# A change to a kernel

A Trainium2 kernel in Tile. Each change is traced through the code before it is run; then its result is given, and at the end why.

## The inputs

From the reference program:

~~~python
D_MODEL = 1024
BATCH = 1
SEQ = 256
DEPTH = 2
GRID_W = 64
CTX_LEN = 256
SSM_GROUP_CH = 16
SSM_GROUPS = 16
SSM_WIDTH = SSM_GROUPS * SSM_GROUP_CH
SSM_STATE = 64
DT_MIN = 0.001
DT_MAX = 0.1
FNET_GROUPS = 4
FNET_GROUP_CH = 64
FNET_WIDTH = FNET_GROUPS * FNET_GROUP_CH
NA_HEADS = 8
NA_HEAD_DIM = 64
NA_WIDTH = NA_HEADS * NA_HEAD_DIM
WIN_ROWS = 8
WIN_COLS = 16
ROPE_THETA = 10000.0
N_BRANCH = 3
D_FF = 2816
N_MOD = 9
LN_EPS = 1e-6
DN_ALPHA = (2 * DEPTH) ** 0.25
DN_BETA = (8 * DEPTH) ** -0.25
COL_SSM = 0
COL_K = COL_SSM + SSM_WIDTH
COL_V = COL_K + NA_WIDTH
COL_CTX_END = COL_V + NA_WIDTH
COL_FNET = COL_CTX_END
COL_Q = COL_FNET + FNET_WIDTH
COL_GATE = COL_Q + NA_WIDTH
W_IN = COL_GATE + N_BRANCH * D_MODEL
kernel_name = 'hybrid_s5_fnet_natten_macaron_deepnorm'
~~~

The reference program's inputs, by name, type and shape:

~~~text
x: float32 [1, 256, 1024]
c: float32 [1, 1024]
ctx: float32 [1, 256, 1024]
c_ctx: float32 [1024]
w_mod: float32 [2, 1024, 9216]
b_mod: float32 [2, 9216]
ln_g: float32 [2, 3, 1024]
ln_b: float32 [2, 3, 1024]
ffn_w_gate: float32 [2, 2, 1024, 2816]
ffn_w_up: float32 [2, 2, 1024, 2816]
ffn_w_down: float32 [2, 2, 2816, 1024]
w_in: float32 [2, 1024, 5120]
ssm_log_dt: float32 [2, 2, 16]
ssm_a_re: float32 [2, 2, 16, 64]
ssm_a_im: float32 [2, 2, 16, 64]
ssm_b_re: float32 [2, 2, 16, 64, 16]
ssm_b_im: float32 [2, 2, 16, 64, 16]
ssm_c_re: float32 [2, 2, 16, 16, 64]
ssm_c_im: float32 [2, 2, 16, 16, 64]
ssm_d: float32 [2, 256]
ssm_w_glu: float32 [2, 256, 256]
ssm_b_glu: float32 [2, 256]
na_rpb: float32 [2, 8, 15, 31]
w_br_ssm: float32 [2, 256, 1024]
w_br_fnet: float32 [2, 256, 1024]
w_br_na: float32 [2, 512, 1024]
w_out: float32 [2, 1024, 1024]
~~~

## The kernel

This version passes the check below. Parts that the changes do not touch are left out, as marked.

~~~python
from contextlib import ExitStack
import numpy as np
import concourse.bass as bass
import concourse.tile as tile
from concourse import mybir
from concourse.masks import make_identity
F32 = mybir.dt.float32
F32R = mybir.dt.float32r
I32 = mybir.dt.int32
AF = mybir.ActivationFunctionType
OP = mybir.AluOpType
D = 1024
DFF = 2816
NFF = DFF // 128
DEPTH = 2
KT = 8
LN_EPS = 1e-6
ALPHA = (2 * DEPTH) ** 0.25
TT_S = {0: 0, 1: 0, 2: 1, 3: 1}
Z_PR, Z_PI, Z_T, Z_F, Z_RHO, ZN = 0, 36, 72, 200, 208, 212
S_C, S_T, S_R, SN = 512, 1088, 1600, 1604
class Kernel:
    def __init__(self, tc, ctx, I, out):
        self.tc, self.nc, self.I, self.out = tc, tc.nc, I, out
        E = ctx.enter_context
        P = lambda **k: E(tc.tile_pool(**k))
        self.const = P(name="const", bufs=1)
        self.wraw = P(name="wraw", bufs=4)
        self.whl = P(name="whl", bufs=4)
        self.sm = P(name="sm", bufs=6)
        self.dram = P(name="dram", bufs=1, space=bass.MemoryType.DRAM)
    def early(self):
        return self.tc.high_priority(offset=self.tc.cur_priority - self.mark)
    def pool(self, es, name, side="left"):
        return es.enter_context(self.tc.tile_pool(name=name, bufs=1, reuse_waits="tile", side=side))
    def psum(self, es, **n):
        for k, b in n.items():
            setattr(self, "ps" + k, es.enter_context(self.tc.tile_pool(
                name="ps" + k, bufs=b, space=bass.MemoryType.PSUM, reuse_waits="tile",
                side="right" if k == "g" else "left")))
    def chunk(self, ap, n=2048, pool=None, bufs=None):
# ... lines 42 to 44 left out
        for o in range(0, n, 1024):
            m = min(1024, n - o)
            raw = self.wraw.tile([128, 1024], F32, name="raw", tag="raw")
            nc.sync.dma_start(raw[:, :m], ap[:, o:o + m])
            hi = pool.tile([128, 1024], F32R, name="whi", tag="whi", bufs=bufs)
            lo = pool.tile([128, 1024], F32R, name="wlo", tag="wlo", bufs=bufs)
            nc.scalar.copy(hi[:, :m], raw[:, :m])
            self.nlo += 1
            e = nc.gpsimd if self.pool_lo and self.nlo % self.pool_lo == 0 else nc.vector
            e.tensor_sub(lo[:, :m], raw[:, :m], hi[:, :m].bitcast(F32))
            res.append((hi, lo))
        return res
    def mm3(self, ps, a, b, start, stop):
        mm = self.nc.tensor.matmul
        mm(ps, a[0], b[0], start=start, stop=False)
        mm(ps, a[0], b[1], start=False, stop=False)
        mm(ps, a[1], b[0], start=False, stop=stop)
    def setup(self, pool):
        nc, I, C = self.nc, self.I, self.const
        self.h = C.tile([128, 4, D], F32, name="h")
        self.ident = C.tile([128, 128], F32, name="ident")
        make_identity(nc, self.ident)
        self.mhalf = C.tile([128, 1], F32, name="mhalf")
        nc.vector.memset(self.mhalf, -0.5)
        self.gates = {}
        cr = pool.tile([128, KT, 32], F32, name="cr")
        nc.sync.dma_start(cr, I["cT"])
        self.cT = C.tile([128, KT, 32], F32, name="cTs")
        nc.scalar.activation(self.cT, cr, AF.Silu)
        self.cb = C.tile([128, 2, D], F32, name="cb")
        self.bmT = C.tile([128, DEPTH, 72], F32, name="bmT")
        nc.sync.dma_start(self.bmT, I["b_modT"])
        self.modT = C.tile([128, 48, 2], F32, name="modT", bufs=2)
        self.modT = {0: self.modT}
        self.uhi = C.tile([128, KT, 512], F32R, name="uhi")
        self.ulo = C.tile([128, KT, 512], F32R, name="ulo")
# ... lines 81 to 85 left out
    def mod_chunk(self, l, n, pool=None, tag="d"):
        nc, I = self.nc, self.I
        if l not in self.modT:
            self.modT[l] = self.const.tile([128, 48, 2], F32, name="modT", tag="modT", bufs=2)
        psum = getattr(self, "ps" + tag)
        ps = psum.tile([128, 512], F32, name="pm", tag=tag)
        for r in range(2):
            src = I["w_mod"][l, n, r].rearrange("p q c -> p (q c)")
            if pool:
                w = pool.tile([128, 4, 512], F32, name="wm", tag="wm", bufs=4)
                nc.sync.dma_start(w.rearrange("p q c -> p (q c)"), src)
                w = [w[:, q] for q in range(4)]
            else:
                w = []
                for o in (0, 1024):
                    raw = self.wraw.tile([128, 1024], F32, name="raw", tag="raw")
                    nc.sync.dma_start(raw, src[:, o:o + 1024])
                    w += [raw[:, :512], raw[:, 512:]]
            for q in range(4):
                nc.tensor.matmul(ps[32 * q:32 * q + 32], self.cT[:, 4 * r + q], w[q], start=r == 0, stop=r == 1,
                                 tile_position=(0, 32 * q))
            if r == 0:
                yield
        sb = self.sm.tile([128, 512], F32, name="msb", tag="msb", bufs=1)
        nc.scalar.copy(sb, ps)
        yield
        pt = psum.tile([128, 4, 128], F32, name="pmt", tag=tag)
        for j in range(4):
            nc.tensor.transpose(pt[:, j], sb[:, 128 * j:128 * j + 128], self.ident)
        res = self.sm.tile([128, 2, 4], F32, name="mred", tag="mred", bufs=2)
        nc.vector.tensor_reduce(res, pt.rearrange("p j (q r) -> p r j q", q=4)[:, 0:2],
                                axis=mybir.AxisListType.X, op=OP.add)
        self.mod_out(l, n, res, psum, tag)
    def mod_out(self, l, n, res, psum, tag):
# ... lines 120 to 122 left out
        if i % 3 != 2:
            slot = 8 * (i - i // 3) + 4 * half
            V.scalar_tensor_tensor(self.modT[l][:, slot:slot + 4].rearrange("p b s -> p s b"), res,
                                   1.0 if i % 3 == 1 else 0.0, bias, op0=OP.add, op1=OP.add)
            return
        V.tensor_add(res, res, bias)
        pt = psum.tile([8, 128], F32, name="pgt", tag=tag)
        nc.tensor.transpose(pt, res.rearrange("p s b -> p (s b)"), self.ident)
        row = self.sm.tile([8, 128], F32, name="grw", tag="grw", bufs=1)
        V.tensor_scalar(row, pt, 1.0 if i == 5 else 0.5, None, op0=OP.mult)
        if (l, i) not in self.gdram:
            self.gdram[l, i] = self.dram.tile([2, D], F32, name=f"gd{l}{i}")
# ... lines 135 to 137 left out
    def mod_dve(self, l, n):
        nc, I = self.nc, self.I
        V = nc.vector
        if l not in self.modT:
            self.modT[l] = self.const.tile([128, 48, 2], F32, name="modT", tag="modT", bufs=2)
        res = self.sm.tile([128, 2, 2, 4], F32, name="mres", tag="mres", bufs=3)
        i, half = divmod(n, 2)
        for b in range(4):
            raw = self.wraw.tile([128, 1024], F32, name="raw", tag="raw")
            nc.sync.dma_start(raw, I["w_modT"][l, n, b])
            junk = self.psd.tile([128, 512], F32, name="pj", tag="d")
# ... lines 149 to 156 left out
    def bn(self, tt, ch):
        if ch == 0 or tt not in self.bst:
            self.bst[tt] = self.sm.tile([128, 2, 6], F32, name="bst", tag="bst")
        self.nc.vector.bn_stats(self.bst[tt][:, ch], self.h[:, tt, 512 * ch:512 * ch + 512])
    def rsqrt(self, var, scale):
        nc = self.nc
        v = self.sm.tile([128, 2], F32, name="nv", tag="nv")
        nc.vector.tensor_scalar(v[:, 0:1], var, scale, LN_EPS, op0=OP.mult, op1=OP.add)
        nc.gpsimd.tensor_tensor(v[:, 1:2], v[:, 0:1], self.mhalf, op=OP.pow)
        return v[:, 1:2]
    def row_stats(self, tt):
        mv = self.sm.tile([128, 2], F32, name="mv", tag="mv")
        self.nc.vector.bn_aggr(mv, self.bst.pop(tt))
        return mv[:, 0:1], self.rsqrt(mv[:, 1:2], 1.0)
    def normed(self, pool, tt, nmu, rs, bufs=2):
        nc = self.nc
        xn = pool.tile([128, D], F32, name="xn", tag="xn", bufs=bufs)
        nb = self.sm.tile([128, 1], F32, name="nb", tag="nb")
        nc.vector.tensor_mul(nb, nmu, rs)
        nc.scalar.activation(xn, self.h[:, tt], AF.Identity, bias=nb, scale=rs)
        return xn
    def modulate(self, pool, l, slot, tt, xn, gs=(0, 1), dve=0):
        nc = self.nc
        s = TT_S[tt]
        cs = slice(128 * tt, 128 * tt + 128)
        for g in gs:
            pt = self.psd.tile([128, 4, 128], F32, name="put", tag="d")
            for j in range(4):
                nc.tensor.transpose(pt[:, j], xn[:, 128 * (4 * g + j):128 * (4 * g + j) + 128], self.ident)
            v = pool.tile([128, 4, 128], F32, name="uv", tag="uv", bufs=2)
            for j in range(4):
# ... lines 188 to 194 left out
            ks = slice(4 * g, 4 * g + 4)
            nc.vector.tensor_copy(self.uhi[:, ks, cs], v)
            (nc.vector if dve else nc.gpsimd).tensor_sub(self.ulo[:, ks, cs], v, self.uhi[:, ks, cs].bitcast(F32))
    def load_gate(self, pool, l, gate, streams):
        nc, r = self.nc, {}
        for s in streams:
            t = pool.tile([128, D], F32, name=f"gbc{s}", tag=f"gbc{s}", bufs=1)
            nc.sync.dma_start(t, self.gdram[l, gate][s:s + 1, :].to_broadcast([128, D]))
            r[s] = t
        return r
    def load_norm(self, pool, l, i):
        nc, I, r = self.nc, self.I, {}
        r["g"] = pool.tile([128, D], F32, name="lng", tag="lng", bufs=1)
        nc.sync.dma_start(r["g"], I["ln_g"][l, i:i + 1].to_broadcast([128, D]))
        r["b"] = pool.tile([128, D], F32, name="lnb", tag="lnb", bufs=1)
        nc.sync.dma_start(r["b"], I["ln_b"][l, i:i + 1].to_broadcast([128, D]))
        return r
    def evac(self, pool, nrm, tt, ch, ps, first, final):
        nc = self.nc
        cs = slice(512 * ch, 512 * ch + 512)
        t = pool.tile([128, 512], F32, name="ev", tag="ev", bufs=2)
        nc.vector.tensor_mul(t, ps, nrm[TT_S[tt]][:, cs])
        hh = self.h[:, tt, cs]
        if first:
            nc.vector.scalar_tensor_tensor(hh, hh, ALPHA, t, op0=OP.mult, op1=OP.add)
        else:
            nc.vector.tensor_add(hh, hh, t)
        if final:
            self.bn(tt, ch)
    def boundary(self, pool, nrm, tt, nxt):
# ... lines 225 to 227 left out
        xn = pool.tile([128, D], F32, name="xn1", tag="xn", bufs=2)
        q = sm.tile([128, 3], F32, name="q", tag="q")
        nc.vector.scalar_tensor_tensor(xn, h, mu, nrm["g"], op0=OP.subtract, op1=OP.mult)
        nc.vector.scalar_tensor_tensor(h, xn, rs, nrm["b"], op0=OP.mult, op1=OP.add, accum_out=q[:, 0:1])
        if nxt is None:
            nc.sync.dma_start(self.out[128 * tt:128 * tt + 128], h)
            return
        nc.vector.tensor_scalar(q[:, 1:2], q[:, 0:1], -1.0 / D, None, op0=OP.mult)
        nc.scalar.activation(xn, h, AF.Square, bias=q[:, 1:2], accum_out=q[:, 2:3])
        self.modulate(pool, *nxt, tt, self.normed(pool, tt, q[:, 1:2], self.rsqrt(q[:, 2:3], 1.0 / D)))
    def ffn(self, l, f, tiles, nxt, mid, begun=None, post=()):
        tc, nc, I = self.tc, self.nc, self.I
        T = 128 * len(tiles)
        gate = 2 if f == 0 else 8
        with ExitStack() as es:
# ... lines 243 to 248 left out
            for fh in range(2):
# ... lines 250 to 252 left out
                def hook():
                    for steps, a, b in mid[fh]:
                        if a <= done[0] < b:
                            for i in range(len(steps) * (done[0] - a) // (b - a),
                                           len(steps) * (done[0] + 1 - a) // (b - a)):
                                steps[i]()
                    done[0] += 1
# ... lines 260 to 266 left out
                for m in range(n, 11):
                    W, PS = self.gate_load(l, f, [11 * fh + m])
# ... lines 269 to 276 left out
                for ch in range(2):
                    last = fh == 1 and ch == 1
                    ps = {t: (self.psg.tile([128, 512], F32, name="pd", tag="g") if last else
                              self.psd.tile([128, 512], F32, name="pd", tag="d")) for t in tiles}
                    ws = {}
                    def step(k, t):
                        i = tiles.index(t)
                        hi, lo = ws[k]
                        self.mm3(ps[t], (gt[k][:, 0, 128 * i:128 * i + 128], gt[k][:, 1, 128 * i:128 * i + 128]),
                                 (hi, lo), start=k == 0, stop=k == 10)
# ... lines 287 to 301 left out
                    for t in tiles:
                        for k in range(11):
                            step(k, t)
                        self.evac(pool, nrm, t, ch, ps[t], False, True)
                        if t < 2:
                            self.boundary(bp, nrm, t, nxt)
# ... lines 308 to 312 left out
    def gate_load(self, l, f, ms, outer=False):
        ap = self.I["w_gu"]
        W = {}
        for m, kh in [(m, kh) for kh in range(2) for m in ms] if outer else [(m, kh) for m in ms for kh in range(2)]:
            W[m - ms[0], kh] = lambda m=m, kh=kh: self.chunk(ap[l, f, m, :, 1024 * kh:1024 * kh + 1024], 1024)[0]
        PS = [[self.psg.tile([128, 512], F32, name="p" + x, tag="g") for x in "gu"] for m in ms]
        return (W if outer else {k: w() for k, w in W.items()}), PS
    def gate_mm(self, W, PS, a, b, hook=None, khs=(0, 1)):
        for c, kh in [(c, kh) for c in range(len(PS)) for kh in khs]:
            hi, lo = W[c, kh]
            for j in range(4):
                k = 4 * kh + j
                u = (self.uhi[:, k, a:b], self.ulo[:, k, a:b])
                for i in range(2):
                    o = 512 * i + 128 * j
                    self.mm3(PS[c][i][:, a:b], (hi[:, o:o + 128], lo[:, o:o + 128]), u, start=k == 0, stop=k == 7)
            if hook:
                hook()
    def gate_out(self, pool, PS, T):
        nc, gt = self.nc, []
        for pg, pu in PS:
            sg = pool.tile([128, 512], F32, name="sg", tag="sg", bufs=2)
            nc.scalar.activation(sg[:, :T], pg[:, :T], AF.Silu)
            nc.vector.tensor_mul(sg[:, :T], sg[:, :T], pu[:, :T])
            gg = pool.tile([128, 2, 512], F32R, name="gT", tag="gT", bufs=11)
            nc.scalar.copy(gg[:, 0, :T], sg[:, :T])
            nc.vector.tensor_sub(gg[:, 1, :T], sg[:, :T], gg[:, 0, :T].bitcast(F32))
            gt.append(gg)
        return gt
    def exp_acc(self, W, out, x):
        V = self.nc.vector
        MAGIC = 12582912.0
# ... lines 345 to 363 left out
    def sincos(self, W, sn, cs, x):
        V = self.nc.vector
        MAGIC = 12582912.0
# ... lines 367 to 379 left out
        for i in range(1, 15):
            fact.append(fact[-1] * i)
        a, b = W("ta"), W("tb")
        V.tensor_scalar(a, q, 1 / fact[13], None, op0=OP.mult)
# ... lines 384 to 393 left out
        V.tensor_mul(a, a, a)
        V.tensor_scalar(cs, a, -2.0, 1.0, op0=OP.mult, op1=OP.add)
    def zoh(self, pool):
        nc, I = self.nc, self.I
        V, G = nc.vector, nc.gpsimd
        self.zd = self.dram.tile([DEPTH, 8, 128, ZN], F32, name="zd")
        n = 32 * DEPTH
        def W(name, dt=F32, shape=(n,)):
            return pool.tile([128, *shape], dt, name=name, tag=name, bufs=1)
        prm = pool.tile([128, 3, n], F32, name="prm")
        nc.sync.dma_start(prm, I["ssm_a"])
        sgn = pool.tile([128, 1], F32, name="sgn")
        nc.sync.dma_start(sgn, I["sgn"])
        ldt, are, aim = prm[:, 0], prm[:, 1], prm[:, 2]
# ... lines 408 to 426 left out
        def cmul(outr, outi, ar, ai, br, bi, k):
            x = tmp[:, :k]
            b0 = lambda z: z[:, None, :].to_broadcast([128, k, n])
            G.tensor_mul(x, ai, b0(bi))
            G.tensor_mul(outr, ar, b0(br))
            G.tensor_sub(outr, outr, x)
            G.tensor_mul(x, ai, b0(br))
            G.tensor_mul(outi, ar, b0(bi))
            G.tensor_add(outi, outi, x)
# ... lines 436 to 442 left out
        T = {}
# ... lines 444 to 472 left out
        for i in range(2):
            G.tensor_mul(f[:, i], f[:, i], den)
        pk = W("pk", shape=(DEPTH, 8, ZN))
        for l in range(DEPTH):
            cols = slice(32 * l, 32 * l + 32)
            def put(off, src, signed, j=1, es=slice(0, 4)):
                o = pk[:, l, :, off:off + 4 * j].rearrange("p w (j e) -> p w j e", e=4)[:, :, :, es]
                z = src.rearrange("p j (w e) -> p w j e", e=4)[:, :, :, es]
                if signed:
                    G.tensor_scalar(o, z, sgn, None, op0=OP.mult)
                else:
                    G.tensor_copy(o, z)
# ... lines 485 to 492 left out
            put(Z_RHO, rho[:, None, cols], 0)
            nc.gpsimd.dma_start(self.zd[l].rearrange("u p z -> p u z"), pk[:, l])
    def ssm_params(self, l, units, stack):
        nc, I = self.nc, self.I
        q = {}
        def first():
            pool = q["pool"] = self.pool(stack, f"sp{l}")
            q["nsg"] = pool.tile([128, 1], F32, name="nsg")
            nc.sync.dma_start(q["nsg"], I["nsgn"])
            q["dd"] = pool.tile([16, 16, 16], F32, name="dd")
            dr = pool.tile([16, 16, 16], F32, name="dr", tag="kk", bufs=1)
            nc.sync.dma_start(dr.rearrange("p g c -> p (g c)"), I["ssm_d"][l:l + 1].to_broadcast([16, 256]))
            nc.gpsimd.tensor_mul(q["dd"], dr, self.ident[:16, None, :16].to_broadcast([16, 16, 16]))
        steps = [first]
        for i, u in enumerate(units):
            steps.append(lambda u=u: self.ssm_prep(l, q["pool"], u, q))
            if i:
                steps.append(lambda u=units[i - 1]: self.ssm_s1(l, q["pool"], u, q))
        return steps + [lambda: self.ssm_s1(l, q["pool"], units[-1], q)]
    def ssm_prep(self, l, pool, u, q):
        nc, I = self.nc, self.I
        G = nc.gpsimd
        T = lambda nm, shape, bufs=1: pool.tile(shape, F32, name=nm, tag=nm, bufs=bufs)
        prm = T("sprm", [128, 4, 4, 16])
        nc.gpsimd.dma_start(prm, I["ssm_bc"][l, u])
        Z = T("zk", [128, ZN])
# ... lines 519 to 553 left out
    def ssm_s1(self, l, pool, u, q):
        nc = self.nc
        st, bb, wbs, ca = q.pop(u)
        pt = self.psd.tile([128, 4, 128], F32, name="pst", tag="d")
        for c in range(4):
            nc.tensor.transpose(pt[:, c], wbs[:, c, c // 2:c // 2 + 8].rearrange("p s c -> p (s c)"), self.ident)
        nc.scalar.copy(st[:, :512], pt.rearrange("p c k -> p (c k)"))
        pk = self.psd.tile([16, 4, 8, 16], F32, name="psk", tag="d")
        for c in range(4):
            nc.tensor.matmul(pk[:, c], bb[:, 0, c], ca[:, c, c // 2:c // 2 + 8], start=True, stop=True)
        kk = pool.tile([16, 2, 15, 16], F32, name="kk", tag="kk", bufs=1)
        nc.scalar.copy(kk[:, :, 0:8], pk[:, 2:4])
        nc.scalar.copy(kk[:, :, 8:15], pk[:, 0:2, 1:8])
        nc.vector.tensor_add(kk[:, :, 7], kk[:, :, 7], pk[:, 0:2, 0])
        nc.vector.tensor_add(kk[:, :, 7], kk[:, :, 7], q["dd"][:, 2 * u:2 * u + 2])
        self.kd[l, u] = self.dram.tile([16, 2, 240], F32, name=f"kd{l}{u}")
        nc.gpsimd.dma_start(self.kd[l, u], kk.rearrange("p g b c -> p g (b c)"))
        self.sd[l, u] = self.dram.tile([128, SN], F32, name=f"sd{l}{u}")
        nc.scalar.dma_start(self.sd[l, u], st)
    def ssm_s2(self, l, pool, u, U):
        nc = self.nc
        V = nc.vector
        T = lambda nm, shape, bufs=1: pool.tile(shape, F32, name=nm, tag=nm, bufs=bufs)
# ... lines 577 to 579 left out
        base = self.kd[l, u][:]
        nc.sync.dma_start(mt, bass.AP(tensor=base.tensor, offset=base.offset,
                                      ap=[[16, 8], [480, 16], [240, 2], [1, 128]]))
        rho = T("rho", [128, 4, 64])
        nc.gpsimd.tensor_mul(rho, st[:, S_R:S_R + 4, None].to_broadcast([128, 4, 64]),
                             self.msk[:, None, :].to_broadcast([128, 4, 64]))
        H = T("H", [128, 4, 64], 2)
        nc.gpsimd.memset(H[:, 0:2, 32:33], 0.0)
        nc.gpsimd.memset(H[:, 2:4, 63:64], 0.0)
        pv = self.pss.tile([128, 4, 64], F32, name="psv", tag="s")
        for c in range(4):
            g = 2 * (u % 4) + c % 2
            rhs = U[:, g].rearrange("p (h n) -> p h n", h=2)[:, ::-1, :] if c < 2 else U[:, g, ::-1]
            nc.tensor.matmul(pv[:, c], st[:, 128 * c:128 * c + 128], rhs, start=True, stop=True)
        tc_, ts = (st[:, S_T + 256 * i:S_T + 256 * i + 256].rearrange("p (c n) -> p c n", c=4) for i in range(2))
        x1, x2, gs = T("x1", [128, 4, 64]), T("x2", [128, 4, 64]), T("gs", [128, 4, 64])
# ... lines 596 to 607 left out
        V.tensor_sub(H[:, 2:4, 62::-1], x1[:, 2:4, 0:63], x2[:, 2:4, 0:63])
        return st, mt, H, U
    def ssm_s3(self, u, q, yh, NR):
        nc = self.nc
        st, mt, H, U = q
        ca = st[:, S_C:S_C + 576].rearrange("p (c j k) -> p c j k", c=4, j=9)
        py = self.pss.tile([64, 2, 128], F32, name="psy", tag="s")
        for g in range(2):
            mm = nc.tensor.matmul
            mm(py[:NR, g], U[:, 2 * (u % 4) + g, :NR], mt[:, g], start=True, stop=False)
            mm(py[:NR, g], H[:, g, :NR], ca[:, g, 1:9], start=False, stop=False)
            mm(py[:NR, g], H[:, 2 + g, :NR], ca[:, 2 + g, 0:8], start=False, stop=True)
        for g in range(2):
            ch = 32 * (u % 4) + 16 * g
            nc.scalar.copy(yh[:NR, :, ch:ch + 16], py[:NR, g].rearrange("n (t c) -> n t c", t=8))
    def ssm_stream(self, l, pool, zt, yS, T):
        NR = T // 8
# ... lines 625 to 627 left out
        self.msk = pool.tile([128, 64], F32, name="msk")
# ... lines 629 to 631 left out
        def load(hf):
            zr = pool.tile([64, 8, 128], F32, name="zr", tag="ga", bufs=1)
            nc.sync.dma_start(zr, zv[:, :, 128 * hf:128 * hf + 128])
            Zs = pool.tile([64, 8, 8, 16], F32, name="Zs", tag="Zs", bufs=1)
            nc.scalar.copy(Zs, zr.rearrange("n s (g c) -> n g s c", g=8)[:, :, ::-1])
            yh[hf] = pool.tile([64, 8, 128], F32, name="yh", tag="yh", bufs=1)
            yield 1
            pu = self.pss.tile([128, 8, 64], F32, name="psu", tag="s")
            for g in range(8):
                nc.tensor.transpose(pu[:, g], Zs[:, g].rearrange("n s c -> n (s c)"), self.ident[:64, :64])
            U = pool.tile([128, 8, 64], F32, name="U", tag="U", bufs=2)
            nc.scalar.copy(U, pu)
            yield 1
            return U
        q = {}
        for hf in range(2):
            U = yield from load(hf)
# ... lines 649 to 654 left out
            self.ssm_s3(u, q.pop(u), yh[hf], NR)
            yield from self.ssm_half(l, pool, yh[hf], yS[:, hf, :T], NR)
        yield 1
        self.glu(l, pool, yS, T)
    def ssm_half(self, l, pool, yh, yg, NR):
        nc = self.nc
        x = yh[:NR].rearrange("n t c -> n (t c)")
        a = pool.tile([64, 1024], F32, name="ga", tag="ga", bufs=1)[:NR]
        nc.scalar.activation(a, x, AF.Square)
        nc.vector.tensor_scalar(a, a, 0.044715, 1.0, op0=OP.mult, op1=OP.add)
        nc.vector.tensor_mul(a, a, x)
        nc.scalar.activation(a, a, AF.Tanh, scale=0.7978845608028654)
        nc.vector.scalar_tensor_tensor(x, a, 1.0, x, op0=OP.add, op1=OP.mult)
        yield 1
        pt = self.pss.tile([128, 8, 64], F32, name="psyt", tag="s")
        for t in range(8):
            nc.tensor.transpose(pt[:, t, :NR], yh[:NR, t], self.ident[:NR, :NR])
        nc.scalar.activation(yg.rearrange("p (n t) -> p t n", t=8), pt[:, :, :NR], AF.Copy, scale=0.5)
    def glu(self, l, pool, yS, T):
        nc, I = self.nc, self.I
        w = pool.tile([128, 2, 256], F32, name="wglu", tag="p", bufs=3)
        nc.sync.dma_start(w, I["w_glu"][l])
        b = pool.tile([128, 2], F32, name="bglu")
        nc.sync.dma_start(b, I["b_glu"][l])
        nc.vector.tensor_scalar(b, b, 0.5, None, op0=OP.mult)
        pz = [self.pss.tile([128, 512], F32, name="psz", tag="s") for m in range(2)]
        for m in range(2):
            for k in range(2):
                nc.tensor.matmul(pz[m][:, :T], w[:, k, 128 * m:128 * m + 128], yS[:, k, :T],
                                 start=k == 0, stop=k == 1)
        for m in range(2):
            th = pool.tile([128, 512], F32, name="gth", tag="p", bufs=3)
            nc.scalar.activation(th[:, :T], pz[m][:, :T], AF.Tanh, bias=b[:, m:m + 1], scale=0.5)
            nc.vector.scalar_tensor_tensor(yS[:, m, :T], th[:, :T], 1.0, yS[:, m, :T], op0=OP.add, op1=OP.mult)
    def fnet(self, l, pool, zf, yF, T):
        nc, I = self.nc, self.I
        cs = pool.tile([128, 256], F32, name="dft64")
        nc.sync.dma_start(cs, I["dft64"])
        big = pool.tile([128, 2, 2, 256], F32, name="dft256", tag="PT", bufs=2)
        nc.sync.dma_start(big, I["dft256"])
        for s in range(T // 256):
            A = pool.tile([128, 2, 2, 2, 128], F32, name="fA", tag="PT", bufs=2)
            for t in range(2):
                pa = self.psa.tile([128, 2, 256], F32, name="psf", tag="a")
                for c in range(2):
                    o = 256 * s + 128 * t
                    nc.tensor.matmul(pa[:, c], zf[c][:, o:o + 128], cs, start=True, stop=True)
                nc.scalar.copy(A[:, t].rearrange("p c i k -> p (c i k)"), pa.rearrange("p c k -> p (c k)"))
            yield 1
            po = self.psa.tile([128, 2, 256], F32, name="pso", tag="a")
            for c in range(2):
                for i in range(4):
                    t, j = divmod(i, 2)
                    nc.tensor.matmul(po[:, c], A[:, t, c, j], big[:, t, j], start=i == 0, stop=i == 3)
            nc.scalar.activation(yF[:, :, 256 * s:256 * s + 256], po, AF.Copy, scale=1.0 / 128)
            yield 1
    def rope(self, pool, src, dst):
        nc = self.nc
        pp = self.psa.tile([128, 512], F32, name="psr", tag="a")
        nc.tensor.matmul(pp[:, :256], self.perm, src, start=True, stop=True)
        t = pool.tile([128, 256], F32, name="rt", tag="rt", bufs=1)
        nc.gpsimd.tensor_mul(t, src, self.rcos)
        nc.vector.tensor_mul(dst, pp[:, :256], self.rsin)
        nc.vector.tensor_add(dst, dst, t)
    def softmax_x(self, l, pool, h, qt, kr, qr):
        nc, I = self.nc, self.I
        V, sm = nc.vector, self.sm
        b = 64 * (h % 2)
        ps = self.psa.tile([128, 512], F32, name="pss_", tag="a")
        nc.tensor.matmul(ps, qr[b:b + 64, 128 * qt:128 * qt + 128], kr[b:b + 64], start=True, stop=True)
        bias = pool.tile([128, 256], F32, name="bias", tag="bias", bufs=3)
        nc.sync.dma_start(bias, I["na_bias"][l, h, qt])
        p = pool.tile([128, 512], F32, name="p", tag="p", bufs=3)
        q = sm.tile([128, 6], F32, name="aq", tag="aq")
# ... lines 729 to 736 left out
        V.tensor_scalar(p, p, q[:, 5:6], None, op0=OP.mult)
        return p
    def softmax_c(self, pool, h, kr, qr):
        nc, V = self.nc, self.nc.vector
        b = 64 * (h % 2)
        ps = self.psa.tile([128, 2, 256], F32, name="psc_", tag="a")
        for qt in range(2):
            o = 256 + 128 * qt
            nc.tensor.matmul(ps[:, qt], qr[b:b + 64, o:o + 128], kr[b:b + 64, 256:], start=True, stop=True)
        p = pool.tile([128, 512], F32, name="pc", tag="p", bufs=3)
        q = self.sm.tile([128, 6], F32, name="ac", tag="aq")
# ... lines 748 to 753 left out
        for qt in range(2):
            V.tensor_scalar(p[:, 256 * qt:256 * qt + 256], p[:, 256 * qt:256 * qt + 256], q[:, 4 + qt:5 + qt],
                            None, op0=OP.mult)
        return p
    def transpose_p(self, pool, p, dst):
        nc = self.nc
        pt = self.psa.tile([128, 4, 128], F32, name="ppt", tag="a")
        for i in range(4):
            nc.tensor.transpose(pt[:, i], p[:, 128 * i:128 * i + 128], self.ident)
        nc.scalar.copy(dst, pt)
    def attention(self, l, pool, pk, pq, v, yN, pair, T):
        nc = self.nc
        kx = pool.tile([128, 256], F32, name="kx", tag="kx", bufs=2)
        kr = pool.tile([128, 512], F32, name="kr", tag="kr", bufs=2)
        qr = pool.tile([128, 512], F32, name="qr", tag="qr", bufs=2)
        nc.scalar.copy(kx, pk[:, :256])
        nc.scalar.copy(kr[:, 256:], pk[:, 256:])
        qx = pool.tile([128, 256], F32, name="qx", tag="kx", bufs=2)
        nc.scalar.activation(qx, pq[:, :256], AF.Copy, scale=0.125)
        if T == 512:
            nc.scalar.activation(qr[:, 256:], pq[:, 256:], AF.Copy, scale=0.125)
        yield 1
        self.rope(pool, kx, kr[:, :256])
        self.rope(pool, qx, qr[:, :256])
        yield 1
        jobs = []
        for hh in range(2):
            jobs += [(hh, 0), (hh, 1)] + ([(hh, 2)] if T == 512 else [])
        PT, PC, P = {}, {}, {}
        def first(j):
            hh, i = jobs[j]
            h = 2 * pair + hh
            P[j] = self.softmax_x(l, pool, h, i, kr, qr) if i < 2 else self.softmax_c(pool, h, kr, qr)
        def second(j):
            hh, i = jobs[j]
            if i < 2:
                if i == 0:
                    PT[hh] = pool.tile([128, 4, 256], F32, name="PT", tag="PT", bufs=2)
                self.transpose_p(pool, P[j], PT[hh][:, :, 128 * i:128 * i + 128])
            else:
                PC[hh] = pool.tile([128, 2, 256], F32, name="PC", tag="PC", bufs=1)
                self.transpose_p(pool, P[j], PC[hh].rearrange("p k (q c) -> p q k c", q=2))
        po = {}
        def pv(hh):
            b, c = 64 * hh, 128 * pair + 64 * hh
            if not po:
                po[0] = self.psa.tile([128, 512], F32, name="po", tag="a")
            parts = [(0, PT[hh], 4)] + ([(256, PC[hh], 2)] if T == 512 else [])
            for o, q, n in parts:
                for k in range(n):
                    nc.tensor.matmul(po[0][b:b + 64, o:o + 256], v[:, 4 - n + k, c:c + 64], q[:, k],
                                     start=k == 0, stop=k == n - 1, tile_position=(0, b))
        first(0)
        for j in range(len(jobs)):
            yield 1
            if j + 1 < len(jobs):
                first(j + 1)
            second(j)
            if j == len(jobs) // 2 - 1:
                yield 1
                pv(0)
        yield 1
        pv(1)
        nc.scalar.copy(yN[:, pair, :T], po[0][:, :T])
    @staticmethod
    def interleave(main, sides):
        live = True
        while live or sides:
            if live:
                live = next(main, 0) is None
            for x in list(sides):
                x[0] -= 1
                if x[0] <= 0 or not live:
                    x[0] = next(x[1], 0)
                    if not x[0]:
                        sides.remove(x)
    def gate_cols(self, l, d, T, stationary):
        self.gates[d] = []
        for b in range(3):
            i, c = divmod(3 * d + b, 2)
            if i not in self.gw:
                self.gw = {i: self.chunk(self.I["w_in"][l, 8 + i])}
            ps = self.psg.tile([128, 512], F32, name="pgg", tag="g")
            self.gates[d].append(ps)
            yield from stationary(self.gw[i], c, T, ps)
    def mixer(self, l, tiles, nxt, fill=((), ())):
        nc, I = self.nc, self.I
        T = 128 * len(tiles)
        NR = T // 8
        W = lambda i: self.chunk(I["w_in"][l, i])
        def moving(ws, stores, tps):
            for tp in tps:
                for w, store in zip(ws, stores):
                    ps = self.psg.tile([128, 2, 256], F32, name="pgm", tag="g")
                    for t in range(2):
                        tt = 2 * tp + t
                        cs = slice(128 * tt, 128 * tt + 128)
                        for k in range(KT):
                            hi, lo = w[k // 4]
                            o = 256 * (k % 4)
                            self.mm3(ps[:, t], (self.uhi[:, k, cs], self.ulo[:, k, cs]),
                                     (hi[:, o:o + 256], lo[:, o:o + 256]), start=k == 0, stop=k == 7)
                        if t == 0:
                            yield
                    store(tp, ps)
                    yield
        def stationary(w, c, n, ps):
            for k in range(KT):
                hi, lo = w[k // 4]
                o = 256 * (k % 4) + 128 * c
                self.mm3(ps[:, :n], (hi[:, o:o + 128], lo[:, o:o + 128]),
                         (self.uhi[:, k, :n], self.ulo[:, k, :n]), start=k == 0, stop=k == 7)
                if k == 3 and n == 512:
                    yield
            yield
        with ExitStack() as eg:
# ... lines 870 to 872 left out
            yS = mo.tile([128, 2, 512], F32, name="yS")
            yF = mo.tile([128, 2, 512], F32, name="yF")
            yN = mo.tile([128, 4, 512], F32, name="yN")
            self.gates = {}
            with ExitStack() as es:
                pool = self.pool(es, f"m1{l}")
                self.psum(es, a=3, s=2)
                self.perm = pool.tile([128, 128], F32, name="perm")
                nc.sync.dma_start(self.perm, I["perm"])
                self.rcos = pool.tile([128, 256], F32, name="rcos")
                nc.sync.dma_start(self.rcos, I["rcos"])
                self.rsin = pool.tile([128, 256], F32, name="rsin")
                nc.sync.dma_start(self.rsin, I["rsin"])
                zt = self.dram.tile([512, 256], F32, name=f"zt{l}")
                v = pool.tile([128, 4, 512], F32, name="v")
                sides = []
                def store_z(tp, ps):
                    z = pool.tile([128, 2, 256], F32, name="zs", tag="zs", bufs=1)
                    nc.scalar.copy(z, ps)
                    nc.scalar.dma_start(zt[256 * tp:256 * tp + 256].rearrange("(t p) c -> p t c", p=128), z)
                def store_v(i):
                    return lambda tp, ps: nc.vector.tensor_copy(
                        v[:, 2 * tp:2 * tp + 2, 256 * i:256 * i + 256], ps)
                def main():
                    ws = [W(0), W(2)]
                    sides.append([0, self.ssm_stream(l, pool, zt, yS, T)])
                    with self.early():
                        for _ in moving(ws, (store_z, store_v(0)), (0,)):
                            pass
                    yield
                    yield from moving(ws, (store_z, store_v(0)), (1,))
                    w = W(1)
                    zf = []
                    for c in range(2):
                        ps = self.psg.tile([128, 512], F32, name="pgf", tag="g")
                        yield from stationary(w, c, T, ps)
                        zf.append(pool.tile([128, 512], F32, name="zf", tag="kr", bufs=2))
                        nc.scalar.copy(zf[c][:, :T], ps[:, :T])
                    sides.append([1, self.fnet(l, pool, zf, yF, T)])
                    yield from moving([W(3)], [store_v(1)], (0, 1))
                    for pair in range(4):
                        w = W(4 + pair)
                        pk = self.psg.tile([128, 512], F32, name="pgk", tag="g")
                        yield from stationary(w, 0, 512, pk)
                        pq = self.psg.tile([128, 512], F32, name="pgq", tag="g")
                        yield from stationary(w, 1, T, pq)
                        sides.append([1, self.attention(l, pool, pk, pq, v, yN, pair, T)])
                    yield from self.gate_cols(l, 0, T, stationary)
                    sides.append([1, filler()])
                def filler():
                    for step in self.mods(1, fill[0], "s"):
                        step()
                        yield 1
                self.interleave(main(), sides)
            with ExitStack() as es:
                outer = self.pool(es, f"m2{l}")
                yT = outer.tile([128, 2, KT, 512], F32R, name="yT")
                with ExitStack() as e2:
                    self.psum(e2, d=5)
                    self.merge(l, self.pool(e2, f"m3{l}"), (yS, yF, yN), yT, T, stationary)
                eo.close()
                with ExitStack() as e2:
                    pool = self.pool(e2, f"m4{l}")
                    nrm = self.load_gate(pool, l, 5, sorted({TT_S[t] for t in tiles}))
                    nrm |= self.load_norm(pool, l, 1)
                    self.psum(e2, d=3, o=2)
                    w = [[x for i in range(2) for x in self.chunk(I["w_out"][l, ch, i], 2048, *((pool, 4) if ch else ()))] for ch in range(2)]
                    for t in tiles:
                        ts = slice(128 * t, 128 * t + 128)
                        for ch in range(2):
                            ps = (self.psg if ch else self.pso).tile([128, 512], F32, name="pd", tag="go"[1 - ch])
                            for k in range(KT):
                                hi, lo = w[ch][k // 2]
                                o = 512 * (k % 2)
                                self.mm3(ps, (yT[:, 0, k, ts], yT[:, 1, k, ts]),
                                         (hi[:, o:o + 512], lo[:, o:o + 512]), start=k == 0, stop=k == 7)
                            self.evac(pool, nrm, t, ch, ps, True, True)
                        if t < 2:
                            self.boundary(pool, nrm, t, nxt)
# ... lines 952 to 956 left out
    def merge(self, l, pool, ys, yT, T, stationary):
        nc, I = self.nc, self.I
        yS, yF, yN = ys
        bh = pool.tile([128, 2, 8, 512], F32R, name="bh")
        wb = self.chunk(I["w_br"][l, 0])
        for j in range(8):
            src = (yS[:, j] if j < 2 else yF[:, j - 2] if j < 4 else yN[:, j - 4])[:, :T]
            sc = 0.5 if j < 2 else 1.0
            nc.scalar.activation(bh[:, 0, j, :T], src, AF.Copy, scale=sc)
# ... lines 966 to 968 left out
        for d in range(KT):
            if d % 2 == 0 and d:
                wb = self.chunk(I["w_br"][l, d // 2])
            th = pool.tile([128, 3, 512], F32, name="th", tag="th", bufs=1)
            for b, ps in enumerate(self.gates.pop(d)):
                nc.scalar.activation(th[:, b, :T], ps[:, :T], AF.Tanh, scale=0.5)
            if d + 1 < KT:
                for _ in self.gate_cols(l, d + 1, T, stationary):
                    pass
            y = pool.tile([128, 512], F32, name="ym", tag="ym", bufs=1)
            t = pool.tile([128, 512], F32, name="yt", tag="yt", bufs=1)
            for b, (j0, j1) in enumerate(spans):
                ps = self.psd.tile([128, 512], F32, name="pdb", tag="d")
# ... lines 982 to 993 left out
    def mods(self, l, ns, tag="d"):
        return self.steps([self.mod_chunk(l, n, None, tag) for n in ns], 3)
    @staticmethod
    def steps(gens, n):
        return [lambda g=g: next(g, None) for g in gens for i in range(n)]
    def run(self):
        nc = self.nc
        with ExitStack() as ep:
            self.psum(ep, g=4, d=4)
            with ExitStack() as es:
                pool = self.pool(es, "in")
                self.setup(pool)
                def mod(n):
                    for _ in self.mod_chunk(0, n, pool):
                        pass
                def norm(t):
                    nc.sync.dma_start(self.h[:, t], self.I["hx"][:, t])
                    self.bn(t, 0)
                    self.bn(t, 1)
                    mu, rs = self.row_stats(t)
                    nmu = self.sm.tile([128, 1], F32, name="nmu", tag="nmu")
                    nc.vector.tensor_scalar(nmu, mu, -1.0, None, op0=OP.mult)
                    return self.normed(pool, t, nmu, rs, 4)
                mod(0)
                xn = [norm(0), norm(1)]
# ... lines 1019 to 1022 left out
                mod(1)
                for t in range(2, 4):
                    self.modulate(pool, 0, 0, t, xn[t], (0,), 2)
                mod(3)
                W, PS = self.gate_load(0, 0, range(2), True)
                V = {(c, 0): W[c, 0]() for c in range(2)}
                V |= {(c, 1): W[c, 1]() for c in range(2)}
                self.gate_mm(V, PS, 0, 256, None, (0,))
                for t in range(2):
                    self.modulate(pool, 0, 0, t, xn[t], (1,), 2)
                self.gate_mm(V, PS, 0, 256, None, (1,))
                for t in range(2, 4):
                    self.modulate(pool, 0, 0, t, xn[t], (1,), 2)
                self.gate_mm(V, PS, 256, 512)
                for i, n in enumerate(("c", "c_ctx")):
                    nc.sync.dma_start(self.cb[:, i], self.I[n].to_broadcast([128, D]))
                nc.scalar.activation(self.cb, self.cb, AF.Silu)
                self.zoh(self.pool(es, "zoh", "right"))
            al = [0, 1, 2, 3]
            M = lambda l, a, b: self.steps([self.mod_dve(l, n) for n in range(a, b)], 4)
            def mid(es):
                sp = self.ssm_params(0, range(8), es)
                return ([(M(0, 4, 9), 4, 22), (sp[:3], 18, 22)],
                        [(M(0, 9, 16), 0, 22), (sp[3:], 0, 22)])
            self.ffn(0, 0, al, (0, 2), mid, PS)
        self.mixer(0, al, (0, 4), (range(3), ()))
        def mid(es):
            sp = self.ssm_params(1, range(8), es)
            return [(M(0, 16, 18), 4, 22), (M(1, 3, 4), 4, 22), (sp[:8], 4, 22)], [(M(1, 4, 7), 0, 22), (sp[8:], 0, 22)]
        self.ffn(0, 1, al, (1, 0), mid)
        self.ffn(1, 0, al, (1, 2), lambda es: ([(M(1, 7, 13), 4, 22)], [(M(1, 13, 18), 0, 22)]))
        self.mixer(1, al[:2], (1, 4), (range(18, 18), range(18, 18)))
        self.ffn(1, 1, al[:2], None, lambda es: ([], []))
def host(inp):
    f = lambda n: np.asarray(inp[n])
    c = np.ascontiguousarray
    A = {}
    hx = np.concatenate([f("x")[0], f("ctx")[0]], 0)
    A["hx"] = c(hx.reshape(4, 128, D).transpose(1, 0, 2))
    cT = np.zeros((128, KT, 32), np.float32)
    cT[:, :, 0] = f("c")[0].reshape(KT, 128).T
    cT[:, :, 1] = f("c_ctx").reshape(KT, 128).T
    A["cT"] = cT
    A["w_mod"] = c(f("w_mod").reshape(DEPTH, 2, 4, 128, 18, 512).transpose(0, 4, 1, 3, 2, 5))
    A["w_modT"] = c(f("w_mod").reshape(DEPTH, D, 18, 4, 128).transpose(0, 2, 3, 4, 1))
    A["c"], A["c_ctx"] = c(f("c").reshape(1, D)), c(f("c_ctx").reshape(1, D))
    A["b_mod"] = c(f("b_mod"))
    A["b_modT"] = c(f("b_mod").reshape(DEPTH, 72, 128).transpose(2, 0, 1))
    A["ln_g"], A["ln_b"] = c(f("ln_g")), c(f("ln_b"))
    gu = np.stack([f("ffn_w_gate"), f("ffn_w_up")], 2)
    gu = gu.reshape(DEPTH, 2, 2, 2, 4, 128, NFF, 128)
    A["w_gu"] = c(gu.transpose(0, 1, 6, 5, 3, 2, 4, 7)).reshape(DEPTH, 2, NFF, 128, 2048)
    dn = f("ffn_w_down").reshape(DEPTH, 2, 2, 11, 128, 2, 512)
    A["w_dn"] = c(dn.transpose(0, 1, 2, 5, 4, 3, 6))
    w = f("w_in")
    cols = [np.arange(0, 256), np.arange(1280, 1536), np.arange(768, 1024), np.arange(1024, 1280)]
    for p in range(4):
        cols.append(np.concatenate([256 + 128 * p + np.arange(128), 1536 + 128 * p + np.arange(128)]))
    gates = [2048 + b * D + d * 128 + np.arange(128) for d in range(KT) for b in range(3)]
    cols += [np.concatenate(gates[2 * i:2 * i + 2]) for i in range(12)]
    def stat(m):
        n = m.shape[2] // 256
        return c(m.reshape(DEPTH, KT, 128, n, 256).transpose(0, 3, 2, 1, 4)).reshape(DEPTH, n, 128, 2048)
    A["w_in"] = stat(w[:, :, np.concatenate(cols)])
    A["w_br"] = stat(np.concatenate([f("w_br_ssm"), f("w_br_fnet"), f("w_br_na")], 1))
# ... lines 1088 to 1092 left out
    def cols32(m):
        m = m.reshape(DEPTH, 2, 8, 2, *m.shape[3:])
        return np.swapaxes(m, 1, 2).reshape(DEPTH, 32, *m.shape[4:])
    a = [np.broadcast_to(cols32(f("ssm_log_dt"))[:, :, None], (DEPTH, 32, 64)), cols32(f("ssm_a_re")),
         cols32(f("ssm_a_im"))]
# ... lines 1098 to 1132 left out
    A["na_bias"] = c(bias.reshape(DEPTH, 8, 2, 128, 256))
    return A
def kernel(**inputs):
    import concourse.bacc as bacc
    from concourse.bass_utils import run_bass_kernel_spmd
    nc = bacc.Bacc("TRN2", target_bir_lowering=False, num_devices=1)
    arrays = host(inputs)
    I = {n: nc.dram_tensor("in_" + n, a.shape, mybir.dt.from_np(a.dtype), kind="ExternalInput").ap()
         for n, a in arrays.items()}
    out = nc.dram_tensor("out_h", (256, D), F32, kind="ExternalOutput").ap()
    with tile.TileContext(nc) as tc, ExitStack() as ctx:
        Kernel(tc, ctx, I, out).run()
    r = run_bass_kernel_spmd(nc, [{"in_" + n: a for n, a in arrays.items()}], core_ids=[0])
    return np.asarray(r.results[0]["out_h"]).reshape(1, 256, D)
~~~

## The check

Each version is built for the chip and then run in the instruction-level simulator with its race detector on. The run must end, and the outputs must be finite and agree with the reference within bounds. A version can fail by a data race, a semaphore race, a deadlock, NaN or inf, wrong values, a read of memory that it has not written, or a refusal by the build. The simulator fills memory that was never written with NaN and refuses most reads of bytes that still belong to an earlier tile. Tile gives a tile its slot at its first write; tiles of one tag take their slots in the order in which the code first writes them, while other ready work may be reordered; a deadlock over slots is found when the kernel is built.

## Change 1, to the kernel above

~~~diff
--- before.py
+++ after.py
@@ -686,7 +686,7 @@
             th = pool.tile([128, 512], F32, name="gth", tag="p", bufs=3)
             nc.scalar.activation(th[:, :T], pz[m][:, :T], AF.Tanh, bias=b[:, m:m + 1], scale=0.5)
             nc.vector.scalar_tensor_tensor(yS[:, m, :T], th[:, :T], 1.0, yS[:, m, :T], op0=OP.add, op1=OP.mult)
-    def fnet(self, l, pool, zf, yF, T):
+    def fnet(self, l, pool, yF, T):
         nc, I = self.nc, self.I
         cs = pool.tile([128, 256], F32, name="dft64")
         nc.sync.dma_start(cs, I["dft64"])
@@ -698,7 +698,7 @@
                 pa = self.psa.tile([128, 2, 256], F32, name="psf", tag="a")
                 for c in range(2):
                     o = 256 * s + 128 * t
-                    nc.tensor.matmul(pa[:, c], zf[c][:, o:o + 128], cs, start=True, stop=True)
+                    nc.tensor.matmul(pa[:, c], yF[:, c, o:o + 128], cs, start=True, stop=True)
                 nc.scalar.copy(A[:, t].rearrange("p c i k -> p (c i k)"), pa.rearrange("p c k -> p (c k)"))
             yield 1
             po = self.psa.tile([128, 2, 256], F32, name="pso", tag="a")
@@ -901,22 +901,27 @@
                             pass
                     yield
                     yield from moving(ws, (store_z, store_v(0)), (1,))
-                    w = W(1)
-                    zf = []
-                    for c in range(2):
-                        ps = self.psg.tile([128, 512], F32, name="pgf", tag="g")
-                        yield from stationary(w, c, T, ps)
-                        zf.append(pool.tile([128, 512], F32, name="zf", tag="kr", bufs=2))
-                        nc.scalar.copy(zf[c][:, :T], ps[:, :T])
-                    sides.append([1, self.fnet(l, pool, zf, yF, T)])
-                    yield from moving([W(3)], [store_v(1)], (0, 1))
-                    for pair in range(4):
+                    for pair in range(0, 1):
                         w = W(4 + pair)
                         pk = self.psg.tile([128, 512], F32, name="pgk", tag="g")
                         yield from stationary(w, 0, 512, pk)
                         pq = self.psg.tile([128, 512], F32, name="pgq", tag="g")
                         yield from stationary(w, 1, T, pq)
                         sides.append([1, self.attention(l, pool, pk, pq, v, yN, pair, T)])
+                    yield from moving([W(3)], [store_v(1)], (0, 1))
+                    for pair in range(1, 4):
+                        w = W(4 + pair)
+                        pk = self.psg.tile([128, 512], F32, name="pgk", tag="g")
+                        yield from stationary(w, 0, 512, pk)
+                        pq = self.psg.tile([128, 512], F32, name="pgq", tag="g")
+                        yield from stationary(w, 1, T, pq)
+                        sides.append([1, self.attention(l, pool, pk, pq, v, yN, pair, T)])
+                    w = W(1)
+                    for c in range(2):
+                        ps = self.psg.tile([128, 512], F32, name="pgf", tag="g")
+                        yield from stationary(w, c, T, ps)
+                        nc.scalar.copy(yF[:, c, :T], ps[:, :T])
+                    sides.append([1, self.fnet(l, pool, yF, T)])
                     yield from self.gate_cols(l, 0, T, stationary)
                     sides.append([1, filler()])
                 def filler():
@@ -1045,10 +1050,10 @@
                 return ([(M(0, 4, 9), 4, 22), (sp[:3], 18, 22)],
                         [(M(0, 9, 16), 0, 22), (sp[3:], 0, 22)])
             self.ffn(0, 0, al, (0, 2), mid, PS)
-        self.mixer(0, al, (0, 4), (range(3), ()))
+        self.mixer(0, al, (0, 4), (range(0), ()))
         def mid(es):
             sp = self.ssm_params(1, range(8), es)
-            return [(M(0, 16, 18), 4, 22), (M(1, 3, 4), 4, 22), (sp[:8], 4, 22)], [(M(1, 4, 7), 0, 22), (sp[8:], 0, 22)]
+            return [(M(0, 16, 18), 4, 22), (M(1, 0, 4), 4, 22), (sp[:8], 4, 22)], [(M(1, 4, 7), 0, 22), (sp[8:], 0, 22)]
         self.ffn(0, 1, al, (1, 0), mid)
         self.ffn(1, 0, al, (1, 2), lambda es: ([(M(1, 7, 13), 4, 22)], [(M(1, 13, 18), 0, 22)]))
         self.mixer(1, al[:2], (1, 4), (range(18, 18), range(18, 18)))
~~~

### Trace

1. The diff, in order.
   - `fnet` signature: `zf` is dropped.
   - `fnet` body: the stationary operand becomes `yF[:, c, o:o + 128]` (pool `mo`, SBUF, F32).
   - `main()`: pair 0 moves ahead of `W(3)`, pairs 1 to 3 follow it, and `W(1)` with `fnet` comes last. This touches tags `kr`, `PT` (bufs=2), `a` (PSUM, 3) and `g`.
   - The fnet projection is copied to `yF`, with no `zf` tile.
   - The filler becomes `range(0)`, and the second `mid` has `M(1, 0, 4)` instead of `M(1, 3, 4)`. This touches tags `modT`, `mres`, `raw` and `d`.

2. In-place `yF`. For s=0 the matmuls read columns 0..127 and 128..255 of both c, then `po` is evacuated to 0..255. For s=1, 256..511 is read and then written. Does s=0 overwrite anything s=1 reads? The ranges are disjoint. `nc.scalar.copy(yF[:, c, :T], ps[:, :T])` writes [128, T] for both c before `fnet` is appended. Tile tracks write after read on the evacuation. The operand is F32 in SBUF with unit step, legal for TensorE. Closed.

3. `v` for the early pair. `pv` reads `v[:, 4 - n + k, c:c + 64]` with c = 0 or 64 for pair 0. `store_v(0)` fills channels 0..255 for tp 0 and 1 before the pair is appended. Pair 1 reads 128..255. Pairs 2 and 3 read 256..511, filled by `store_v(1)` before they are appended. Closed.

4. The `mods` move. Previously `mod_chunk` made n=0,1,2 of layer 1, then `M(1, 3, 4)` made n=3. Now `mod_dve` makes 0..3. Four generators of four steps give 16 steps over hooks 4..21 of fh=0. The boundary into (1, 0) is in fh=1, ch=1, so it is traced later. `mod_dve` creates `modT[1]` if absent, with bufs=2. The rest of `mod_dve` is left out, but it already serves n=3 and n=4..17. Nothing printed fails.

5. Step schedule of one attention at T=512 (six jobs), counting `yield 1`:
   - s1 copies
   - s2 rope
   - s3 first(0)
   - s4 first(1), second(0), which writes PT[0]
   - s5 first(2), second(1)
   - s6 first(3), second(2)
   - s7 pv(0), which takes `po`
   - s8 first(4), second(3), which writes PT[1]
   - s9 first(5), second(4)
   - s10 second(5), which writes PC
   - s11 pv(1) and the copy from `po`

   A side that yields 1 advances once per pass of `interleave`. Between two pair appends main yields four times (two `stationary` calls, two yields each at n=512). So pair p is at s(k+4) when pair p+1 is at s(k).

6. Does `PT` hold with attentions alone? PT[0] lives s4..s7 and PT[1] lives s8..s11. Pair 2's PT[1] overlaps pair 3's PT[0], so both slots are full and none is spare. This alone fits.

7. Where does `fnet` enter? Number the passes by pair 3's step. Pass 1 traces the first half of c=0, pass 2 its end, pass 3 the first half of c=1, and pass 4 its end. In pass 5 main copies to `yF` and appends `fnet`, before the first yield of `gate_cols`. The list order is pair 2, pair 3, `fnet`. Pass 5 is therefore: pair 2 at s9, pair 3 at s5, then the first step of `fnet`. That step writes `big` (tag PT), `pa` for t=0 (tag a), `A` (tag PT) and `pa` for t=1 (tag a).

8. `PT` order by first write: pair 2 PT[1] (pass 4), pair 3 PT[0] (pass 4), `big`, `A` of s=0, `A` of s=1 (pass 7), then pair 3 PT[1] (pass 8). `big` needs one of the two live slots and `A` needs the other, since `big` is read until the `po` matmuls of s=1. So `A` needs both pair 2's PT[1] and pair 3's PT[0] released.

9. Tag `a` order with three banks. Pair 2's `po` was taken at its s7 (pass 3) and is released only by the copy at s11 (pass 7). In pass 5 come the scores and `ppt` of pair 2 (job 5, job 4) and of pair 3 (job 2, job 1), which drain into `p`, PT[1] and PT[0]. Then come `pa` t=0 and `pa` t=1. Pass 6 follows: pair 2's `ppt` for second(5), pair 3's scores for job 3 and `ppt` for second(2), and the `po` of `fnet` for s=0. Pass 7 brings pair 3's `po`.

   With pair 2's `po`, `pa` t=0 and `pa` t=1 resident, all three banks are held when pair 2's `ppt` for job 5 wants one.

10. Can any of the three be released?
    - `pa` t=0 and t=1 need `nc.scalar.copy(A[:, t]...)`, so they need `A`'s slot.
    - Pair 2's `po` needs all of pv(1), whose `parts` include `(256, PC[hh], 2)`. PC[1] is written from the `ppt` of job 5, which has no bank.

11. Can reordering rescue it? The PT part of pair 2's pv(1) reads PT[1], complete after second(4) in pass 5, and writes a `po` that already has its bank. It could run early, release pair 2's PT[1] and let `big` in. `A` still needs pair 3's PT[0]. Its reader is pv(0) of pair 3, which writes pair 3's `po`. That is a new tile of tag `a`, behind pair 2's `ppt` in first-write order, and no bank is free anyway. The ring is: `A` waits for PT[0] of pair 3, which waits for `po` of pair 3, which waits for a bank held by `pa`, which waits for `A`. The other exit, pair 2's `po`, waits for a bank too. No ready instruction breaks it.

12. Could `pa` t=1 not get its bank? It precedes the pass-6 tiles of its tag, and the pass-5 tiles before it drain without `fnet`, so it does. Does left-out text shift the passes? The yields of `stationary`, `attention`, `gate_cols` and `interleave` are printed. `ssm_stream` uses tag `s` and its own side entry. The left-out softmax lines have no call-site effect on the counts. The ring stands.

13. Why was the old place free of it? `fnet` started before `W(3)` and before any attention existed. `big` and both `A` tiles were first written ahead of every PT[0], and no `po` was held.

14. Weighing: the in-place `yF`, the `v` reads and the modulation move close. The slot ring over `PT` and `a` in layer 0 follows from first-write order and does not depend on timing. The forecast is that the build's scheduling finds a deadlock before anything runs.

Verdict before the run: it deadlocks (chance of passing: 6 in 100).

### Result

The version deadlocked.

~~~text
DeadlockException: Deadlock detected!
Tile ppt_5653 (needed by I-5654, InstMatmult from kernel.py::762) is waiting for a slot of tag 'a' of pool 'psa' (bufs=3); all of that tag's slots are held by po_5487, psf_5632, psf_5636.
Tile fA_5631 (needed by I-5635, InstTensorCopy from kernel.py::702) is waiting for a slot of tag 'PT' of pool 'm10' (bufs=2); all of that tag's slots are held by PT_5558, dft256_5629.
Tile whi_5913 (needed by I-5915, InstTensorCopy from kernel.py::51) is waiting for a slot of tag 'whi' (without tag= or offset=, a tile's tag is its name) of pool 'whl' (bufs=4); all of that tag's slots are held by whi_5773, whi_5779, whi_5856, whi_5862.
Tile raw_6075 (needed by I-6076, InstDMACopy from kernel.py::48) is waiting for a slot of tag 'raw' (without tag= or offset=, a tile's tag is its name) of pool 'wraw' (bufs=4); all of that tag's slots are held by raw_5911, raw_5917, raw_6013, raw_6019.
Tile pgg_5886 (needed by I-5887, InstMatmult from kernel.py::59) is waiting for a slot of tag 'g' of pool 'psg' (bufs=3); all of that tag's slots are held by pgg_5578, pgg_5691, pgg_5783.
If the tiles on a line above must be live at the same time, raise bufs= for their tag or give some of them another tag.
  line 1148, in kernel: with tile.TileContext(nc) as tc, ExitStack() as ctx:
~~~

## Trying a fix

Steps 8, 9 and 11 found this ring. On tag `a`, `po_5487` is pair 2's output and `psf_5632`, `psf_5636` are both `pa` tiles, while `ppt_5653` waits. `fA_5631` waits because `PT_5558` and `dft256_5629` hold `PT`. The `whi`, `raw` and `pgg` lines likely follow.

~~~diff
--- before.py
+++ after.py
@@ -922,6 +922,8 @@
                         yield from stationary(w, c, T, ps)
                         nc.scalar.copy(yF[:, c, :T], ps[:, :T])
+                    yield from self.gate_cols(l, 0, T, stationary)
+                    while sides:
+                        yield
                     sides.append([1, self.fnet(l, pool, yF, T)])
-                    yield from self.gate_cols(l, 0, T, stationary)
                     sides.append([1, filler()])
                 def filler():
~~~

`sides` is empty only once every attention has traced `pv(1)` and its copy, so all their `PT` and `a` tiles precede those of `fnet`, at both values of T. A fixed delay would end early in layer 1, where main stops sooner. The wait ends because no side needs `fnet`, and it adds no tile. The remaining risk is a later fault in layer 1 or in the moved modulation, which the deadlock could have hidden; it looks small. Chance of passing: 88 in 100.

The patched version passed the check.

The run confirms that the build finds no ring and the outputs agree; it was not run on a chip. The patch cures the fault and keeps the in-place `yF` and `M(1, 0, 4)`. It gives up tracing `fnet` among the attention steps and `gate_cols`. Projecting into `yF` and appending `fnet` before the first pair is another possible place. The tie of the `whi`, `raw` and `pgg` lines to the ring stays likely.

## Why change 1 failed

The rule that decides is the stated one: a slot is taken at first write, in code order within a tag. A ring across two tags therefore follows from where `fnet` enters the code order, whatever the timing. Before the change, the append of `fnet` ahead of `W(3)` and of all attentions protected these lines.

On a chip. The build stops while the instructions are being ordered, so no program exists and nothing reaches a chip.

On a chip. The build stops while the instructions are being ordered, so no program exists and nothing reaches a chip.

The trace in hindsight. The forecast was right, by the true cause. Steps 8 to 11 decided it, on the schedule of step 5 and the passes of step 7. One sentence of step 5 is too wide: four yields lie between the appends of pairs 1 and 2 and of pairs 2 and 3, but `moving([W(3)], ...)` adds four more between pairs 0 and 1, so pair 0 is eight steps ahead of pair 1. The ring needs only pairs 2 and 3, for which the count of four is right. The message confirms the three holders of tag `a` and layer 0 (`m10`). The slot held by `dft256_5629` agrees with step 11, where pair 2's `PT[1]` is released early and only `A` stays out. Step 12's doubt about the second `pa` is settled by `psf_5636` among the holders. Steps 4 and 12 leaned on left-out lines of `mod_dve`, `ssm_stream` and the softmaxes. The patched version keeps the in-place `yF`, the early pair 0 and `M(1, 0, 4)`, so steps 2, 3 and 4 hold in the simulator.

To carry over. When a generator is moved among interleaved ones that share small tags, count the passes to find which tiles are live where it enters, and follow each of its first tiles across all shared tags (here `PT` and `a`) for a ring.
